# A change to a kernel

A Trainium2 kernel in Tile. Each change is traced through the code before it is run; then its result is given, and at the end why.

## The inputs

From the reference program:

~~~python
D_MODEL = 1024
BATCH = 1
SEQ = 256
DEPTH = 2
GRID_W = 64
CTX_LEN = 256
N_MOD = 9
D_FF = 2816
N_BRANCH = 4
BRANCH_WIDTH = D_MODEL // 2
GLA_HEADS = 4
GLA_DV = BRANCH_WIDTH // GLA_HEADS
GLA_DK = GLA_DV // 2
GLA_RANK = 16
GLA_NORMALIZER = 16.0
GLA_CHUNK = 64
SGU_GROUPS = 4
SGU_GC = BRANCH_WIDTH // SGU_GROUPS
SGU_CHUNK = 128
FNET_GROUPS = 4
FNET_GC = BRANCH_WIDTH // FNET_GROUPS
CONV_TAPS = 3
EPS = 1e-6
IN_SIZES = (GLA_HEADS * GLA_DK, GLA_HEADS * GLA_DK, BRANCH_WIDTH, BRANCH_WIDTH, 2 * GLA_RANK,
            BRANCH_WIDTH, BRANCH_WIDTH, BRANCH_WIDTH, BRANCH_WIDTH, BRANCH_WIDTH, BRANCH_WIDTH)
COL_Q = GLA_HEADS * GLA_DK
COL_K = 2 * GLA_HEADS * GLA_DK
COL_V = COL_K + BRANCH_WIDTH
COL_R = COL_V + BRANCH_WIDTH
COL_A = COL_R + 2 * GLA_RANK
IN_WIDTH = COL_A + 6 * BRANCH_WIDTH
kernel_name = 'hybrid_gla_sgu_fnet_conv_dit_block'
_drawn_inputs = setup_inputs
def setup_inputs(seed: int = 0) -> dict:
    key = jax.random.key(seed)
    ks = jax.random.split(key, 22)
    def nrm(k, shape, scale):
        return scale * jax.random.normal(k, shape, jnp.float32)
    return {
        'x': nrm(ks[0], (BATCH, SEQ, D_MODEL), 1.0),
        'c': nrm(ks[1], (BATCH, D_MODEL), 1.0),
        'ctx': nrm(ks[2], (BATCH, CTX_LEN, D_MODEL), 1.0),
        'c_ctx': nrm(ks[3], (D_MODEL,), 1.0),
        'w_ada': nrm(ks[4], (DEPTH, D_MODEL, N_MOD * D_MODEL), 0.5 * D_MODEL ** -0.5),
        'b_ada': nrm(ks[5], (DEPTH, N_MOD * D_MODEL), 0.02),
        'g_norm': 1.0 + nrm(ks[6], (DEPTH, 3, D_MODEL), 0.05),
        'w_ff1': nrm(ks[7], (DEPTH, 2, D_MODEL, D_FF), D_MODEL ** -0.5),
        'w_ff3': nrm(ks[8], (DEPTH, 2, D_MODEL, D_FF), D_MODEL ** -0.5),
        'w_ff2': nrm(ks[9], (DEPTH, 2, D_FF, D_MODEL), D_FF ** -0.5),
        'w_in': nrm(ks[10], (DEPTH, D_MODEL, IN_WIDTH), D_MODEL ** -0.5),
        'w_gla_a2': nrm(ks[11], (DEPTH, 2, GLA_RANK, GLA_HEADS * GLA_DK), GLA_RANK ** -0.5),
        'b_gla_a2': 2.0 + nrm(ks[12], (DEPTH, 2, GLA_HEADS * GLA_DK), 0.1),
        'g_gla_norm': 1.0 + nrm(ks[13], (DEPTH, GLA_HEADS, GLA_DV), 0.05),
        'w_sgu': nrm(ks[14], (DEPTH, SGU_GROUPS, SGU_CHUNK, SGU_CHUNK), 0.5 * SGU_CHUNK ** -0.5),
        'b_sgu': 1.0 + nrm(ks[15], (DEPTH, SGU_GROUPS, SGU_CHUNK), 0.1),
        'w_conv': nrm(ks[16], (DEPTH, CONV_TAPS, BRANCH_WIDTH), CONV_TAPS ** -0.5),
        'w_branch': nrm(ks[17], (DEPTH, N_BRANCH, BRANCH_WIDTH, D_MODEL), BRANCH_WIDTH ** -0.5),
        'w_gate': nrm(ks[18], (DEPTH, N_BRANCH, D_MODEL, D_MODEL), D_MODEL ** -0.5),
        'b_gate': nrm(ks[19], (DEPTH, N_BRANCH, D_MODEL), 0.02),
        'w_out': nrm(ks[20], (DEPTH, D_MODEL, D_MODEL), D_MODEL ** -0.5),
        'g_final': 1.0 + nrm(ks[21], (D_MODEL,), 0.05),
    }
def setup_inputs(seed=0):
    import zlib
    import numpy as np
    out = dict(_drawn_inputs(seed))
    spreads = {}
    factors = {'b_gla_a2': 53.184, 'g_gla_norm': 7.203, 'b_gate': 8.0, 'w_gla_a2': 8.0, 'b_sgu': 2.702}
    for name, (base, spread) in spreads.items():
        noise = np.random.default_rng([zlib.crc32(name.encode()), seed]).standard_normal(out[name].shape)
        drawn = base * np.exp(spread * noise) if base else spread * noise
        out[name] = jnp.asarray(drawn.astype(out[name].dtype))
    for name, factor in factors.items():
        out[name] = (out[name] * factor).astype(out[name].dtype)
    return out
~~~

## The kernel

This version passes the check below. Parts that the changes do not touch are left out, as marked.

~~~python
from contextlib import ExitStack
import concourse.bass as bass
import concourse.tile as tile
from concourse import mybir
from concourse._compat import with_exitstack
F32 = mybir.dt.float32
F32R = mybir.dt.float32r
U8 = mybir.dt.uint8
AF = mybir.ActivationFunctionType
ALU = mybir.AluOpType
D = 1024
KT = 8
FT = 22
PARTS = [(0, 8), (8, 8), (16, 6)]
LAT = (0, 256)
CTX = (256, 256)
BOTH = (0, 512)
EPS = 1e-6
HOLD = 4
DPOOL = 1
TPOOL = (3, 1)
RING = 4
RAW = 4
EVERY = (30 * 512, 36 * 256)
ADA_TAGS = ["gx", "gy", "gf", "gq", "gk", "ga"]
class _Unit:
    def __init__(self, chunks, fn, seven=False):
        self.chunks = chunks
        self.fn = fn
        self.seven = seven
        self.slots = 3 if seven else sum(kind == "w" for kind, *_ in chunks)
class _Program:
    CAP = {"w": RAW, "ada": 2, "ada0": 6}
    def __init__(self, nc, pool):
        self.nc, self.pool = nc, pool
        self.units = []
        self.side = []
        self.nada = 0
        self.limit = RING
        self.work, self.every = 0, 0
    def add(self, chunks, fn, seven=False):
        self.units.append(_Unit(chunks, fn, seven))
    def fetch(self, spec):
# ... lines 44 to 46 left out
        if kind == "w":
            raw = pool.tile([128, 1024], F32, tag="raw", name="raw", bufs=RAW)
        else:
# ... lines 50 to 52 left out
            raw = pool.tile([128, 1024], F32, tag=tag, name="ada_raw")
        nc.sync.dma_start(out=raw[:, :n], in_=src)
        return raw, n
    def split(self, raw, n, hi=None, lo=None, eng=None, later=False):
        nc, pool = self.nc, self.pool
        if hi is None:
            hi = pool.tile([128, 1024], F32R, tag="whi", name="whi", bufs=RING)
            lo = pool.tile([128, 1024], F32R, tag="wlo", name="wlo", bufs=RING)
        nc.scalar.copy(hi[:, :n], raw[:, :n])
        def low():
            (eng or nc.vector).tensor_tensor(lo[:, :n], raw[:, :n], hi[:, :n].bitcast(F32), ALU.subtract)
# ... lines 64 to 68 left out
    def flush(self):
        if self.hold_lows:
            return
        for low in self.lows:
            low()
        self.lows = []
    def sums(self, raws):
        a, b = raws
        lo, hi = slice(0, 512), slice(512, 1024)
        t = self.pool.tile([128, 2, 512], F32, tag="Sa", name="t12")
        tt = self.nc.gpsimd.tensor_tensor
        tt(t[:, 0, :], b[:, lo], a[:, lo], ALU.subtract)
        tt(t[:, 1, :], b[:, hi], t[:, 0, :], ALU.subtract)
        tt(b[:, lo], b[:, hi], b[:, lo], ALU.subtract)
        return t
    def sum4(self, t12, a):
        t = self.pool.tile([128, 512], F32, tag="Sb", name="t4")
        self.nc.gpsimd.tensor_tensor(t, a[:, 512:1024], t12[:, 1, :], ALU.subtract)
        return t
    def tick(self, force=False):
        if not force and self.work < self.every:
            return
        self.work = 0
        while self.side:
            try:
                next(self.side[0])
                return
            except StopIteration:
                self.side.pop(0)
    def drain(self):
        while self.side:
            self.tick(True)
    def steps(self):
        out, f, late = [], 0, []
        for ui, u in enumerate(self.units):
            if not u.chunks:
                continue
# ... lines 106 to 110 left out
            else:
                ws = [(ui, kind, (f + i,)) for i, (kind, *_) in enumerate(u.chunks) if kind == "w"]
                if ws:
                    out += late + ws
                    late = []
            f += n
        return out
    def fetch_ahead(self, need):
        for ada, lst in ((False, self.wlist), (True, self.alist)):
            while lst:
                f = lst[0]
                uj, spec = self.flat[f]
                kind = spec[0]
                if uj > need and self.fetched[kind] >= self.CAP[kind]:
                    break
                if kind == "w" and self.fetched[kind] >= RAW:
                    break
                if ada and self.wlist and uj > max(need, self.flat[self.wlist[0]][0]):
                    break
                self.fetched[kind] += 1
                self.raws[f] = self.fetch(spec)
                lst.pop(0)
    def ahead(self, need=-1):
        while True:
            self.fetch_ahead(need)
            if self.ns >= len(self.todo):
                return
            uj, kind, fs = self.todo[self.ns]
            if self.raws[fs[-1]] is None or kind == "sums" and self.nosums:
                return
            r = [self.raws[f] for f in fs]
# ... lines 142 to 145 left out
            if kind == "w":
                self.fetched["w"] -= 1
                t = self.split(*r[0], eng=self.nc.gpsimd if len(self.flat[fs[0]][1]) > 2 else None)
            elif kind == "sums":
                self.t[uj] = self.sums([x[0] for x in r])
                t = None
            elif kind == "B":
                t = self.split(r[0][0], 1024, later=True)
# ... lines 154 to 160 left out
            elif kind == "T4":
# ... lines 162 to 164 left out
                w4 = [self.pool.tile([128, 512], F32R, tag=n, name=n) for n in ("wsgu", "bsgu")]
                t = self.split(self.t4.pop(uj), 512, *w4, eng=self.nc.gpsimd)
            if t is not None:
                self.got.setdefault(uj, []).append(t)
            self.ns += 1
    def release(self):
        self.held -= 1
        self.freed += 1
        self.flush()
        self.ahead()
    def run(self):
        self.flat = [(ui, s) for ui, u in enumerate(self.units) for s in u.chunks]
        self.todo = self.steps()
        self.wlist = [i for i, (_, s) in enumerate(self.flat) if s[0] != "ada"]
        self.alist = [i for i, (_, s) in enumerate(self.flat) if s[0] == "ada"]
        self.raws = [None] * len(self.flat)
        self.got, self.ns, self.held = {}, 0, 0
        self.lows, self.hold_lows, self.nosums = [], False, True
        self.t, self.t4, self.held4 = {}, {}, False
        self.fetched = dict.fromkeys(self.CAP, 0)
        f = 0
        for ui, u in enumerate(self.units):
            self.flush()
            self.ahead(ui)
            if any(t[0] == ui for t in self.todo[max(self.ns - 2, 0):self.ns]):
                self.flush()
            self.freed = 0
            u.fn(*self.got.pop(ui, []), *[self.raws[f + i][0] for i, (kind, *_) in enumerate(u.chunks) if kind != "w"])
            f += len(u.chunks)
            self.held -= u.slots - self.freed
            if u.seven:
                self.held4 = False
            for kind, *_ in u.chunks:
                if kind != "w":
                    self.fetched[kind] -= 1
@with_exitstack
def kernel_body(ctx: ExitStack, tc: tile.TileContext, I, out: bass.AP):
    nc = tc.nc
    V, S, G, T = nc.vector, nc.scalar, nc.gpsimd, nc.tensor
    cp = ctx.enter_context(tc.tile_pool(name="const", bufs=1))
    pool = ctx.enter_context(tc.tile_pool(name="work", bufs=1))
    ps = ctx.enter_context(tc.tile_pool(name="ps", bufs=1, space=bass.MemoryType.PSUM))
    dr = ctx.enter_context(tc.tile_pool(name="dr", bufs=1, space=bass.MemoryType.DRAM))
    P = _Program(nc, pool)
    def mm_ps(name="mm"):
        return ps.tile([128, 512], F32, tag="mm", name=name, bufs=5)
    def sm_ps(name="sm"):
        return ps.tile([128, 512], F32, tag="sm", name=name, bufs=3)
    def tmp(name="tmp"):
        return pool.tile([128, 512], F32, tag="tmp", name=name, bufs=5)
    def const(name, shape, eng=S):
        t = cp.tile(shape, F32, tag=name, name=name)
        eng.dma_start(out=t, in_=I[name])
        return t
    x = pool.tile([128, KT, 512], F32, tag="x", name="x")
# ... lines 220 to 223 left out
    ones = cp.tile([128, 128], F32, tag="ones", name="ones")
    V.memset(ones, 1.0)
    mhalf = cp.tile([128, 16], F32, tag="mhalf", name="mhalf")
    V.memset(mhalf, -0.5)
    cond = cp.tile([128, KT, 32], F32, tag="cond", name="cond")
# ... lines 229 to 232 left out
    K_ = {}
    def late_consts():
        load_cond()
        K_["qscale"] = const("qscale", [128, 1], nc.sync)
        K_["bgla"] = const("bgla", [128, 2, 4], nc.sync)
        K_["ggla"] = const("ggla", [128, 2, 4], nc.sync)
        K_["bgate"] = const("bgate", [128, 2, 4, KT], nc.sync)
        K_["wconv"] = const("wconv", [128, 2, 3, 4], nc.sync)
        K_["gfin"] = const("gfin", [128, KT], nc.sync)
    def load_masks():
        maskf = pool.tile([128, 7, 128], F32, tag="gk", name="maskf")
        nc.sync.dma_start(out=maskf, in_=I["masks"])
        K_["masks"] = cp.tile([128, 7, 128], U8, tag="masks", name="masks")
        G.tensor_copy(K_["masks"], maskf)
    mods = [cp.tile([128, 72, 2], F32, tag=f"mods{l}", name=f"mods{l}") for l in range(2)]
    ada = {}
    def finish_mod(l, m, ns):
        dst = mods[l][:, 8 * m:8 * m + 8, 0:ns]
        if m in (1, 4, 7):
            g = gnorm[:, 3 * l + m // 3, :]
            V.scalar_tensor_tensor(dst, dst, 1.0, g.unsqueeze(2).to_broadcast([128, KT, ns]), ALU.add, ALU.mult)
        elif m in (2, 8):
            V.tensor_scalar(dst, dst, 0.5, None, ALU.mult)
    def ada_first(m, kt):
        def fn(raw):
            if kt == 0:
                ada["ps"] = sm_ps("ada")
            acc = ada["ps"]
            for j in range(4):
                T.matmul(acc[32 * j:32 * j + 32, 0:256], lhsT=cond[:, kt, :],
                         rhs=raw[:, 256 * j:256 * j + 256], start=(kt == 0), stop=(kt == KT - 1))
            if kt == KT - 1:
                ev = tmp("ada_ev")[:, 0:256]
                S.copy(ev, acc[:, 0:256])
                tr = sm_ps("ada_t")
                for u in range(2):
                    T.transpose(tr[:, 128 * u:128 * u + 128], ev[:, 128 * u:128 * u + 128], ident)
                V.tensor_tensor(
                    mods[0][:, 8 * m:8 * m + 8, :].rearrange("p (j u) v -> p u j v", u=2),
                    tr[:, 0:256].rearrange("p (u j w) -> p u j w", u=2, j=4)[:, :, :, 0:2],
                    bada[:, 0, 8 * m:8 * m + 8].rearrange("p (j u) -> p u j", u=2).unsqueeze(3)
                    .to_broadcast([128, 2, 4, 2]),
                    ALU.add,
                )
                finish_mod(0, m, 2)
        return [("ada0", I["wada0"][kt * 128:(kt + 1) * 128, m * 1024:(m + 1) * 1024])], fn
    def load_cond():
        ada["c"] = [pool.tile([128, 1024], F32, tag=t, name="condb") for t in ("gf", "gq")]
        for i, t in enumerate(ada["c"]):
            S.dma_start(out=t, in_=I["condb"][:, i, :])
    def silu_cond():
        for t in ada["c"]:
            S.activation(out=t, in_=t, func=AF.Silu)
    def ada_unit(l, m, d, mixer):
        ns = 1 if l == 1 and m > 4 else 2
        def q(t):
            return t.rearrange("p (k s i) -> p k s i", k=4, s=2)
        def fn(raw):
            for st in range(ns):
                if st == ns - 1:
                    o = q(raw)
                elif mixer:
                    o = q(pool.tile([128, 1024], F32, tag="Sa", name="junk"))
                else:
                    o = half(st8["hl"][:, 0:4, :], 1)
                V.scalar_tensor_tensor(o, q(raw), 1.0, q(ada["c"][st]),
                                       ALU.mult, ALU.mult, accum_out=mods[l][:, 8 * m + d, st:st + 1])
            if d == KT - 1:
                dst = mods[l][:, 8 * m:8 * m + 8, 0:ns]
                V.tensor_tensor(dst, dst, bada[:, l, 8 * m:8 * m + 8].unsqueeze(2).to_broadcast([128, KT, ns]), ALU.add)
                finish_mod(l, m, ns)
        return [("ada", I["wadaT"][9 * l + m - 2, d])], fn
    def mod(l, m, d, st):
        return mods[l][:, 8 * m + d, st:st + 1]
    def w3(w, nk=KT):
        return w.rearrange("p (k c) -> p k c", c=128)
    def passes(acc, c, w, rhs, k0, nk, first, last, mode="all"):
        c0, cw = c
        hi, lo = w3(w[0]), w3(w[1])
# ... lines 312 to 328 left out
    def hsrc(k):
        return st8["hh"][:, k, :], st8["hl"][:, k, :]
    def split(dst_hi, dst_lo, src, c=BOTH):
        a, b = c[0], c[0] + c[1]
        S.copy(dst_hi[:, a:b], src[:, a:b])
        V.tensor_tensor(dst_lo[:, a:b], src[:, a:b], dst_hi[:, a:b].bitcast(F32), ALU.subtract)
    def gpair(name):
        return (pool.tile([128, 2, 512], F32R, tag="ghi", name=name + "h", bufs=4),
                pool.tile([128, 2, 512], F32R, tag="glo", name=name + "l", bufs=4))
    pairs = {}
    def gtile(name, i):
        if i % 2 == 0:
            pairs[name] = gpair(name)
        h, l = pairs[name]
        return h[:, i % 2, :], l[:, i % 2, :]
    def new_sq():
        st8["sq"] = pool.tile([128, 512], F32, tag="sq", name="sq", bufs=1)
        st8["sq7"] = pool.tile([128, 512], F32, tag="a2", name="sq7", bufs=1)
    def add_sq(d, c, eng=G):
        a, b = c[0], c[0] + c[1]
        x, sq = st8["x"], st8["sq"]
        if d == 0:
            S.activation(out=sq[:, a:b], in_=x[:, d, a:b], func=AF.Square)
            return
        if d == KT - 1:
            S.activation(out=st8["sq7"][:, a:b], in_=x[:, d, a:b], func=AF.Square)
            return
        t = tmp("sqt")
        S.activation(out=t[:, a:b], in_=x[:, d, a:b], func=AF.Square)
        eng.tensor_tensor(sq[:, a:b], sq[:, a:b], t[:, a:b], ALU.add)
    def new_h():
        st8["hh"] = pool.tile([128, KT, 512], F32R, tag="hh", name="hh", bufs=1)
        st8["hl"] = pool.tile([128, KT, 512], F32R, tag="hl", name="hl", bufs=1)
    class Norm:
        def __init__(self, l, m, keep=False):
            self.l, self.m, self.keep = l, m, keep
            self.p, self.t, self.r, self.ready = {}, {}, None, set()
        def ms(self, c):
            c0 = c[0]
            p = self.p[c] = sm_ps("ms")
            for u in range(2):
                for i, sq in enumerate((st8["sq"], st8["sq7"])):
                    T.matmul(p[:, u:u + 1], lhsT=sq[:, c0 + 128 * u:c0 + 128 * u + 128],
                             rhs=ones[:, 0:1], start=(i == 0), stop=(i == 1))
            ms = self.r = pool.tile([128, 16], F32, tag="ms", name="ms", bufs=2)
            V.tensor_scalar(ms[:, 0:2], p[:, 0:2], 1.0 / D, EPS, ALU.mult, ALU.add)
            G.tensor_tensor(ms[:, 2:4], ms[:, 0:2], mhalf[:, 0:2], ALU.pow)
        def diag(self):
            ms = self.r
            dg = self.dg = tmp("dg")[:, 0:256].rearrange("p (u i) -> p u i", u=2)
            V.tensor_tensor(dg, ident.unsqueeze(1).to_broadcast([128, 2, 128]),
                            ms[:, 2:4].unsqueeze(2).to_broadcast([128, 2, 128]), ALU.mult)
        def bc(self, c):
            T.matmul(self.p[c][:, 256:512], lhsT=ones, rhs=self.dg.rearrange("p u i -> p (u i)"),
                     start=True, stop=True)
            return self.p[c][:, 256:512]
        def scaled(self, c):
            l, m, st = self.l, self.m, c[0] // 256
            a, b = c[0], c[0] + c[1]
            bc = self.bc(c)
            ts_ = self.t[c] = []
            for d in range(KT):
                if d % 2 == 0:
                    t2 = tmp("hn")
                t = t2[:, 256 * (d % 2):256 * (d % 2) + 256]
                V.scalar_tensor_tensor(t, st8["x"][:, d, a:b], mod(l, m + 1, d, st), bc, ALU.mult, ALU.mult)
                ts_.append(t)
        def high(self, c):
            l, m, st = self.l, self.m, c[0] // 256
            a, b = c[0], c[0] + c[1]
            if c not in self.t:
                self.scaled(c)
            self.ready.add(c)
            for d in range(KT):
                S.activation(out=st8["hh"][:, d, a:b], in_=self.t[c][d], func=AF.Identity,
                             bias=mod(l, m, d, st), scale=1.0)
# ... lines 405 to 417 left out
        def low_kept(self, c):
            l, m, st = self.l, self.m, c[0] // 256
            a, b = c[0], c[0] + c[1]
            if c == LAT:
                st8["h32"] = [pool.tile([128, 2, 512], F32, tag="ghi", name="h32", bufs=4) for _ in range(4)]
# ... lines 423 to 430 left out
    def half(t, u):
        return t.rearrange("... (s u i) -> ... u s i", s=2, u=2)[(slice(None),) * (len(t.shape) - 1) + (u,)]
    def block_sums_12():
        v = pool.tile([128, 2, 4, 256], F32R, tag="v", name="s12h")
        m = pool.tile([128, 2, 4, 256], F32R, tag="m1", name="s12l")
        s3h, s3l = [pool.tile([128, 4, 256], F32R, tag=t, name=n) for t, n in (("gk", "s3h"), ("ga", "s3l"))]
        s4 = pool.tile([128, 2, 4, 256], F32R, tag="m0", name="s4")
# ... lines 438 to 447 left out
    def block_sums_34():
        for j in range(2):
            a11, a21, a12, a22 = hquarters(j)
            t3, t4 = tmp("ssum"), tmp("ssum")
            V.tensor_tensor(half2(t4), a12, half2(st8["s2"][j]), ALU.subtract)
            V.tensor_tensor(half2(t3), a11, a21, ALU.subtract)
            sum_split(3, j, t4, G)
            sum_split(2, j, t3, G)
    def hquarters(j):
        h32 = st8["h32"]
        return half(h32[j], 0), half(h32[j], 1), half(h32[j + 2], 0), half(h32[j + 2], 1)
    def half2(t):
        return t.rearrange("p (k s i) -> p k s i", k=2, s=2)
    def sum_split(i, j, t, eng):
        hi, lo = [x[:, 2 * j:2 * j + 2, :].rearrange("p k c -> p (k c)") for x in st8["S"][i]]
        S.copy(hi, t)
        eng.tensor_tensor(lo, t, hi.bitcast(F32), ALU.subtract)
    def hblock(u, kh):
        return [half(st8[n][:, 4 * kh:4 * kh + 4, :], u) for n in ("hh", "hl")]
    def sblock(i):
        return st8["S"][i - 1]
    def prod(acc, w, off, x):
        n = 0
        for k in range(4):
            hi, lo = [t[:, off + 128 * k:off + 128 * k + 128] for t in w]
            xh, xl = [t[:, k] for t in x]
            for a, b in ((hi, xh), (hi, xl), (lo, xh)):
                T.matmul(acc, lhsT=a, rhs=b, start=(n == 0), stop=(n == 11))
                n += 1
    def seven(wb, w12, w3b, w4, done):
# ... lines 478 to 500 left out
        done(1, tb)
    def pair_hi(accs, c, ws):
        sl = slice(c[0], c[0] + c[1])
        for k in range(KT):
            for part in range(2):
                for w, acc in zip(ws, accs):
                    T.matmul(acc[:, sl], lhsT=w3(w[part])[:, k, :], rhs=hsrc(k)[0][:, sl],
                             start=(k == 0 and part == 0), stop=False)
                    P.work += c[1]
    def head_group(ws, accs, streams, done):
        N = st8["norm"]
        def norm_ahead():
            N.ms(CTX)
            P.hold_lows = False
            P.flush()
            N.diag()
            N.low(LAT)
        for c in streams:
# ... lines 519 to 539 left out
            if N.keep and c == CTX:
                block_sums_12()
                block_sums_34()
            for i, (w, acc) in enumerate(zip(ws, accs)):
                passes(acc, c, w, hsrc, 0, KT, False, True, "lo")
                if c == streams[-1]:
                    P.release()
                    P.flush()
                done(i, c)
    def tail_group(ds_, ws, rhs, nk, streams, gate, after, nxt):
        N = st8["norm"] = nxt
        P.nosums = True
        for c in streams:
            for i, (d, w) in enumerate(zip(ds_, ws)):
                p = mm_ps()
                passes(p, c, w, rhs, 0, nk, True, True)
                if c == CTX and i == 0:
                    new_h()
                    N.ms(LAT)
# ... lines 559 to 571 left out
        if CTX not in streams:
            new_h()
            N.ms(LAT)
            N.diag()
            for _ in ds_:
                P.release()
    def residual(acc, d, c, gate):
        streams = [LAT, CTX] if c == BOTH else [c]
        x = st8["x"]
        for s in streams:
            a, b = s[0], s[0] + s[1]
            V.scalar_tensor_tensor(x[:, d, a:b], acc[:, a:b], gate(d, s[0] // 256), x[:, d, a:b],
                                   ALU.mult, ALU.add)
    def add_ffn(l, s, m, streams, after, weave, nxt):
# ... lines 586 to 588 left out
        def gate(d, st):
            return mod(l, m + 2, d, st)
        def glu(f, p1, p3):
            sg = tmp("sg")
            S.activation(out=sg[:, a:b], in_=p1[:, a:b], func=AF.Silu)
            g = tmp("g")
            V.tensor_tensor(g[:, a:b], sg[:, a:b], p3[:, a:b], ALU.mult)
            gs[f] = gtile("g", f)
            split(*gs[f], g, rng)
        def w(name, f):
            return ("w", I[name][l, s, f])
        def head(*ws):
            accs = [mm_ps() for _ in ws]
            def done(i, c):
                if c == streams[-1] and i % 2:
                    glu(i // 2, accs[i - 1], accs[i])
            head_group(ws, accs, streams, done)
        def up(f):
            def fn(w1, w3_):
                p1, p3 = mm_ps(), mm_ps()
                passes(p1, rng, w1, hsrc, 0, KT, True, True)
                P.release()
                passes(p3, rng, w3_, hsrc, 0, KT, True, True)
                glu(f, p1, p3)
            return fn
        def up_seven(f, name):
            def silu(u, t):
                S.activation(out=t, in_=t, func=AF.Silu)
                gs["u", u] = t
            def times(u, t):
                if u == 0:
                    gs["g"] = gh, gl = gpair("g")
                    for i in range(2):
                        gs[f + i] = gh[:, i, :], gl[:, i, :]
                gh, gl = gs["g"]
                x = gs["u", u]
                V.tensor_tensor(x, x, t, ALU.mult)
                q = x.rearrange("p (f s i) -> p f s i", f=2, s=2)
                S.copy(half(gh, u), q)
                V.tensor_tensor(half(gl, u), q, half(gh, u).bitcast(F32), ALU.subtract)
            def fn(*ws):
                seven(*ws, silu if name == "w1" else times)
            return fn
        def down(ds_, f0, nf, last):
            def fn(*ws):
                ps_ = [mm_ps() for _ in ds_]
                cuts = [(0, nf - 2), (nf - 2, 2)] if len(ds_) > 1 else [(0, nf)]
                for k0, n in cuts:
                    for w2, p in zip(ws, ps_):
                        passes(p, rng, w2, lambda k: gs[f0 + k0 + k], k0, n, k0 == 0, k0 + n == nf)
                        if k0 + n == nf:
                            P.release()
                for d, p in zip(ds_, ps_):
                    if l == 0 and f0 == 0 and d < HOLD:
                        gs["held"] = gs.get("held", []) + [(p, d)]
                        continue
                    for ph, dh in gs.pop("held", []):
                        residual(ph, dh, rng, gate)
                    residual(p, d, rng, gate)
                    if last:
                        add_sq(d, rng)
                        after(d, rng)
            return fn
        def tail(ds_, f0, nf):
            def fn(*ws):
                tail_group(ds_, ws, lambda k: gs[f0 + k], nf, streams, gate, after, nxt)
            return fn
        for pi, (f0, nf) in enumerate(PARTS):
            fs = list(range(f0, f0 + nf))
            if pi == 0:
                P.add([w(n, f) for f in (0, 1) for n in ("w1", "w3")], head)
                if l == 0 and s == 0:
                    P.add([], late_consts)
                weave("head")
                fs = fs[2:]
            if len(streams) == 2:
                for f in fs[::2]:
                    for n in ("w1", "w3"):
                        P.add([w(n, f), w(n, f + 1)], up_seven(f, n), seven=True)
                        if l == 0 and s == 0 and f == 2 and n == "w1":
                            P.add([], silu_cond)
                        weave("up0" if pi == 0 else "up")
            else:
                for f in fs:
                    P.add([w("w1", f), w("w3", f)], up(f))
                    weave("up0" if pi == 0 else "up")
            lastp = pi == len(PARTS) - 1
            if lastp and l == 0 and s == 0:
                P.add([], load_masks)
            def w2c(d):
                pl = ("pool",) if len(streams) == 2 and d >= DPOOL else ()
                return ("w", I["w2"][l, s, d][:, f0 * 128:(f0 + nf) * 128]) + pl
            nd = KT - 3 if lastp else KT
            if lastp:
                P.add([], new_sq)
            for ds_ in [(0, 1)] + [(d,) for d in range(2, nd)]:
                for _ in ds_[1:]:
                    weave(f"down{pi}")
                P.add([w2c(d) for d in ds_], down(ds_, f0, nf, lastp))
                weave(f"down{pi}")
            if lastp:
                P.add([w2c(d) for d in range(nd, KT)], tail(list(range(nd, KT)), f0, nf))
    def gla_stream(l, c, A, want_o):
        c0 = c[0]
        st = c0 // 256
        Wr, Wl, aT, a2, v = A["Wr"], A["Wl"], A["aT"], A["a2"], A["v"]
        X = pool.tile([128, 4, 256], F32, tag="gx", name="X")
        Y = pool.tile([128, 4, 256], F32, tag="gy", name="Y")
        F = pool.tile([128, 4, 256], F32, tag="gf", name="F")
        K = pool.tile([128, 4, 256], F32, tag="gk", name="K")
        tok = slice(c0, c0 + 256)
        lo_, hi_ = slice(0, 64), slice(64, 128)
        for hp in range(2):
            p = sm_ps("lg")
            for u in range(2):
                T.matmul(p[:, 256 * u:256 * u + 256], lhsT=a2[:, 2 * hp + u, :], rhs=aT[:, tok], start=True, stop=True)
# ... lines 705 to 722 left out
        if want_o:
            Q = pool.tile([128, 4, 256], F32, tag="gq", name="Q")
            M = pool.tile([128, 2, 4, 128], F32, tag="ga", name="A")
            G.memset(K, 0.0)
            for u in range(2):
                p = sm_ps("dg")
                t = slice(c0 + 128 * u, c0 + 128 * u + 128)
                for h in range(4):
# ... lines 731 to 733 left out
        def blk(t, H):
            return t.rearrange("p h (n s i) -> p h n s i", s=2, i=H)
        for lev in range(7):
            H = 1 << lev
            NB = 256 // (2 * H)
            Xb, Yb, Fb = blk(X, H), blk(Y, H), blk(F, H)
            if want_o:
# ... lines 741 to 746 left out
                G.tensor_tensor(Kb[hi_, :, :, 1], Wrb[hi_, :, :, 1], Xb[hi_, :, :, 1], ALU.mult)
            def upd(dst, side, other):
                Fv = F.rearrange("p h (n s i) -> p (h n) s i", s=2, i=H)
                dv = dst.rearrange("p h (n s i) -> p (h n) s i", s=2, i=H)
                V.tensor_tensor(dv[:, :, side], dv[:, :, side],
                                Fv[:, :, other, H - 1:H].to_broadcast([128, 4 * NB, H]), ALU.mult)
# ... lines 753 to 772 left out
        def tot(u, rows):
            return F[rows, :, 128 * u + 127:128 * u + 128].to_broadcast([64, 4, 128])
        def state(name):
            if name == "Sf":
                return pool.tile([128, 4, 128], F32, tag="Sb", name="Sf")
            if "S" not in A:
                A["S"] = pool.tile([128, 2, 4, 128], F32, tag="Sa", name="S01")
            return A["S"][:, int(name[1])]
# ... lines 781 to 823 left out
        for u, Su in ((0, S0), (1, S1)):
# ... lines 825 to 831 left out
            ms = pool.tile([128, 16], F32, tag="ms", name="oms", bufs=2)
# ... lines 833 to 838 left out
    def gla_all(l, A, want_ctx):
        yield from gla_stream(l, CTX, A, want_ctx)
        yield
        yield from gla_stream(l, LAT, A, True)
    def add_mixer(l, both, after, weave, nxt):
# ... lines 844 to 847 left out
        A = {}
        br = {}
        def wT(i):
            return ("w", I["winT"][l, i])
        def evac_qk(acc, h, c):
            s = slice(c[0], c[0] + c[1])
            S.activation(out=A["Wr"][:, h, s], in_=acc[:, s], func=AF.Identity, scale=K_["qscale"][:, 0:1])
            V.tensor_copy(A["Wl"][0:64, h, s], acc[64:128, s])
            V.tensor_scalar(A["Wl"][64:128, h, s], acc[0:64, s], 0.125, None, ALU.mult)
        def head(*ws):
            accs = [mm_ps() for _ in ws]
            def done(i, c):
                if c == CTX:
                    if i == 0:
                        W = pool.tile([128, KT, 512], F32, tag="x", name="W")
                        A["Wr"], A["Wl"] = W[:, 0:4, :], W[:, 4:8, :]
                    evac_qk(accs[i], i, BOTH)
            head_group(ws, accs, streams, done)
        P.add([wT(h) for h in range(4)], head)
        def proj_a(w):
            p = mm_ps()
            passes(p, BOTH, w, hsrc, 0, KT, True, True)
            A["aT"] = pool.tile([128, 512], F32, tag="sq", name="aT", bufs=1)
            S.copy(A["aT"], p)
            A["a2"] = a2 = pool.tile([128, 4, 128], F32, tag="a2", name="a2")
            S.dma_start(out=a2, in_=I["a2"][l])
            A["wsgu"] = pool.tile([128, 4, 128], F32, tag="wsgu", name="wsgu")
            S.dma_start(out=A["wsgu"], in_=I["wsgu"][l])
            A["bsgu"] = pool.tile([128, 4, 128], F32, tag="bsgu", name="bsgu")
            S.dma_start(out=A["bsgu"], in_=I["bsgu"][l])
        P.add([wT(4)], proj_a)
        def natural(dst_key, tag, shape, which, ch, nt, done, each=None):
            def fn(wa, wb):
                if ch == 0:
                    A[dst_key] = pool.tile(shape, F32, tag=tag, name=dst_key)
                dst = A[dst_key]
                for tt in range(nt):
                    p = mm_ps()
                    ops = []
                    for k in range(KT):
                        w = wa if k < 4 else wb
                        wh = w[0].rearrange("p (k c) -> p k c", c=256)[:, k % 4, :]
                        wl = w[1].rearrange("p (k c) -> p k c", c=256)[:, k % 4, :]
                        ts_ = slice(128 * tt, 128 * tt + 128)
                        xh, xl = st8["hh"][:, k, ts_], st8["hl"][:, k, ts_]
                        ops += [(xh, wh), (xh, wl), (xl, wh)]
                    for i, (x_, w_) in enumerate(ops):
                        T.matmul(p[:, 0:256], lhsT=x_, rhs=w_, start=(i == 0), stop=(i == len(ops) - 1))
                        P.work += 256
                        if i % 3 == 2:
                            P.tick()
                    S.copy(dst[:, tt, 256 * ch:256 * ch + 256], p[:, 0:256])
                    if each:
                        each(ch, tt)
                done()
            return [("w", I["winN"][l, which, ch, kh]) for kh in range(2)], fn
        def start_gla():
            P.work, P.every = 0, EVERY[l]
            P.side.append(gla_all(l, A, both))
        P.add(*natural("v", "v", [128, 4, 512], 0, 0, 4, lambda: None))
        P.add(*natural("v", "v", [128, 4, 512], 0, 1, 4, start_gla))
        def stats(ch, tt):
            if ch == 0 and tt == 0:
                A["bst"] = pool.tile([128, 16, 6], F32, tag="bst", name="bst")
                A["bag"] = pool.tile([128, 16, 2], F32, tag="bag", name="bag")
            for g in (2 * ch, 2 * ch + 1):
                i = 4 * tt + g
                V.bn_stats(A["bst"][:, i, :], A["z"][:, tt, 128 * g:128 * g + 128])
                V.bn_aggr(A["bag"][:, i, :], A["bst"][:, i, :])
        def spread():
            n = 4 * ntt
            A["rs"] = pool.tile([128, 16], F32, tag="lnr", name="lnr")
            V.tensor_scalar(A["rs"][:, 0:n], A["bag"][:, 0:n, 1], EPS, None, ALU.add)
            G.tensor_tensor(A["rs"][:, 0:n], A["rs"][:, 0:n], mhalf[:, 0:n], ALU.pow)
        def whiten(g):
            for tt in range(ntt):
                i = 4 * tt + g
                zs = A["z"][:, tt, 128 * g:128 * g + 128]
                V.tensor_scalar(zs, zs, A["bag"][:, i, 0:1], A["rs"][:, i:i + 1], ALU.subtract, ALU.mult)
# ... lines 927 to 929 left out
            def fn(w):
                p = mm_ps()
                passes(p, rng, w, hsrc, 0, KT, True, True)
                P.release()
                if g < 2:
                    four2(g + 2)
                if g == 0:
                    four1(3)
                q = sm_ps("sgu")
                for tt in range(ntt):
                    T.matmul(q[:, 128 * tt:128 * tt + 128], lhsT=A["z"][:, tt, 128 * g:128 * g + 128],
                             rhs=A["wsgu"][:, g, :], start=True, stop=True)
                t = tmp("sgu")
                V.tensor_tensor(t[:, a:b].rearrange("p (n i) -> p n i", i=128),
                                q[:, a:b].rearrange("p (n i) -> p n i", i=128),
                                A["bsgu"][:, g, :].unsqueeze(1).to_broadcast([128, ntt, 128]), ALU.add)
                V.tensor_tensor(t[:, a:b], t[:, a:b], p[:, a:b], ALU.mult)
                br[1, g] = gtile("b1", g)
                split(*br[1, g], t, rng)
            return fn
        four = {}
        def load_four():
            f = pool.tile([128, 5, 256], F32, tag="m1", name="four")
            for n, t in (("cs128", f[:, 0, :]), ("c256", f[:, 1:3, :]), ("s256", f[:, 3:5, :])):
                S.dma_start(out=t, in_=I[n])
                K_[n] = t
        def four1(g):
            pts = []
            for s in range(ntt // 2):
                q = sm_ps("f1")
                for u in range(2):
                    T.matmul(q[:, 256 * u:256 * u + 256],
                             lhsT=four[g][:, 256 * s + 128 * u:256 * s + 128 * u + 128],
                             rhs=K_["cs128"], start=True, stop=True)
                pt = tmp("f1")
                S.copy(pt, q)
                pts.append(pt)
            four[g] = pts
        def four2(g):
            br[2, g] = bh, bl = gtile("b2", g)
            q = sm_ps("f2")
            for s in range(ntt // 2):
                for u in range(2):
                    T.matmul(q[:, 256 * s:256 * s + 256], lhsT=four[g][s][:, 256 * u:256 * u + 128],
                             rhs=K_["c256"][:, u, :], start=(u == 0), stop=False)
                    T.matmul(q[:, 256 * s:256 * s + 256], lhsT=four[g][s][:, 256 * u + 128:256 * u + 256],
                             rhs=K_["s256"][:, u, :], start=False, stop=(u == 1))
            split(bh, bl, q, rng)
        def proj_fn(g):
            def fn(w):
                p = mm_ps()
                passes(p, rng, w, hsrc, 0, KT, True, True)
                f = four[g] = tmp("f")
                S.copy(f[:, a:b], p[:, a:b])
                if g > 1:
                    four2(g - 2)
                if g > 0:
                    four1(g - 1)
                whiten(g)
            return fn
        P.add([], load_four)
        for g in range(4):
            P.add([wT(13 + g)], proj_fn(g))
        for g in range(4):
            P.add([wT(9 + g)], proj_su(g))
        def proj_conv(t_):
            def fn(wc, wx, wb):
                pc = mm_ps()
                passes(pc, rng, wc, hsrc, 0, KT, True, True)
                cc = tmp("cc")
                S.copy(cc[:, a:b], pc[:, a:b])
                P.release()
                px = mm_ps()
                passes(px, rng, wx, hsrc, 0, KT, True, True)
                P.release()
                z = tmp("z")
                V.tensor_tensor(z[:, a:b], cc[:, a:b], px[:, a:b], ALU.mult)
                y = tmp("y")
                def tap(i):
                    return K_["wconv"][:, l, i, t_:t_ + 1]
                V.tensor_scalar(y[:, a:b], z[:, a:b], tap(1), None, ALU.mult)
                rows = [(z[:, 0:256].rearrange("p (r w) -> p r w", w=64), y[:, 0:256].rearrange("p (r w) -> p r w", w=64), 64)]
                if both:
                    rows.append((z[:, 256:512].unsqueeze(1), y[:, 256:512].unsqueeze(1), 256))
                for zr, yr, n in rows:
                    V.scalar_tensor_tensor(yr[:, :, 1:n], zr[:, :, 0:n - 1], tap(0), yr[:, :, 1:n], ALU.mult, ALU.add)
                    V.scalar_tensor_tensor(yr[:, :, 0:n - 1], zr[:, :, 1:n], tap(2), yr[:, :, 0:n - 1], ALU.mult, ALU.add)
                pb = mm_ps()
                passes(pb, rng, wb, hsrc, 0, KT, True, True)
                P.release()
                V.tensor_tensor(y[:, a:b], y[:, a:b], pb[:, a:b], ALU.mult)
                br[3, t_] = gtile("b3", t_)
                split(*br[3, t_], y, rng)
            return fn
        def term(k, dp, first, last):
            def fn(wg0, wg1, wb):
                if first and dp == 0:
                    A["m"] = [pool.tile([128, 4, 512], F32, tag=f"m{i}", name=f"m{i}") for i in range(2)]
                m = [A["m"][i // 4][:, i % 4, :] for i in range(KT)]
                sg = []
                for u, wg in ((0, wg0), (1, wg1)):
                    p = mm_ps()
                    passes(p, rng, wg, hsrc, 0, KT, True, True)
                    P.release()
                    t = tmp("sig")
                    S.activation(out=t[:, a:b], in_=p[:, a:b], func=AF.Sigmoid,
                                 bias=K_["bgate"][:, l, k, 2 * dp + u:2 * dp + u + 1], scale=1.0)
                    sg.append(t)
                for u in range(2):
                    d = 2 * dp + u
                    p = mm_ps()
                    passes(p, rng, wb, lambda kk: br[k, kk], 4 * u, 4, True, True)
                    if u:
                        P.release()
                    if first:
                        V.tensor_tensor(m[d][:, a:b], sg[u][:, a:b], p[:, a:b], ALU.mult)
                        continue
                    V.tensor_tensor(sg[u][:, a:b], sg[u][:, a:b], p[:, a:b], ALU.mult)
                    if last:
                        V.tensor_tensor(m[d][:, a:b], m[d][:, a:b], sg[u][:, a:b], ALU.add)
                        if d < 4:
                            A["mh", d] = gtile("m", d)
                        else:
                            if d == 4:
                                A["mhi"] = pool.tile([128, 4, 512], F32R, tag="v", name="mhi")
                                A["mlo0"] = pool.tile([128, 2, 512], F32R, tag="gk", name="mlo0")
                                A["mlo1"] = pool.tile([128, 2, 512], F32R, tag="ga", name="mlo1")
                            A["mh", d] = (A["mhi"][:, d - 4, :], A["mlo0" if d < 6 else "mlo1"][:, d % 2, :])
                        split(*A["mh", d], m[d], rng)
                    else:
                        G.tensor_tensor(m[d][:, a:b], m[d][:, a:b], sg[u][:, a:b], ALU.add)
            return fn
        def add_terms(k, first=False, last=False, each=lambda: None):
            for dp in range(4):
                pl = [("pool",) if last and i < TPOOL[l] else () for i in range(3)]
                P.add([("w", I["wgate"][l, k, 2 * dp]) + pl[0], ("w", I["wgate"][l, k, 2 * dp + 1]) + pl[1],
                       ("w", I["wbranch"][l, k, dp]) + pl[2]], term(k, dp, first, last))
                each()
        add_terms(1, first=True)
        for t_ in range(4):
            P.add([wT(21 + t_), wT(25 + t_), wT(17 + t_)], proj_conv(t_))
        add_terms(2)
        def proj_r(h):
            def fn(w):
                if h == 0:
                    P.drain()
                p = mm_ps()
                passes(p, rng, w, hsrc, 0, KT, True, True)
                P.release()
                q = sm_ps("oT")
                for tt in range(ntt):
                    T.transpose(q[:, 128 * tt:128 * tt + 128], A["Wr"][:, h, 128 * tt:128 * tt + 128], ident)
                t = tmp("rs")
                S.activation(out=t[:, a:b], in_=p[:, a:b], func=AF.Sigmoid)
                V.scalar_tensor_tensor(t[:, a:b], p[:, a:b], K_["ggla"][:, l, h:h + 1], t[:, a:b], ALU.mult, ALU.mult)
                V.tensor_tensor(t[:, a:b], t[:, a:b], q[:, a:b], ALU.mult)
                br[0, h] = gtile("b0", h)
                split(*br[0, h], t, rng)
                if h == 3:
                    x = pool.tile([128, KT, 512], F32, tag="x", name="x")
                    st8["x"] = x
                    for d in range(KT):
                        S.dma_start(out=x[:, d, a:b], in_=st8["xd"][:, d, a:b])
            return fn
        add_terms(3)
        for h in range(4):
            P.add([wT(5 + h)], proj_r(h))
            if h < 2:
                P.add([], (load_cond, silu_cond)[h])
            else:
                weave("r")
        add_terms(0, last=True, each=lambda: weave("term"))
        def gate(d, st):
            return mod(l, 5, d, st)
        def msrc(k):
            return A["mh", k]
        def wout(*ds_):
            def fn(*ws):
                ps_ = [mm_ps() for _ in ds_]
                for k0, nk in ((0, 6), (6, 2)) if len(ds_) > 1 else ((0, KT),):
                    for w, p in zip(ws, ps_):
                        passes(p, rng, w, lambda k: msrc(k0 + k), k0, nk, k0 == 0, k0 + nk == KT)
                        if k0 + nk == KT:
                            P.release()
                for d, p in zip(ds_, ps_):
                    residual(p, d, rng, gate)
                    add_sq(d, rng)
                    after(d, rng)
            return fn
        def wout_tail(ds_):
            def fn(*ws):
                tail_group(ds_, ws, msrc, KT, [LAT, CTX] if both else [LAT], gate, after, nxt)
            return fn
        P.add([], new_sq)
        P.add([("w", I["wout"][l, d]) for d in range(2)], wout(0, 1))
        weave("wout")
        for d in range(2, 5):
            P.add([("w", I["wout"][l, d])], wout(d))
            weave("wout")
        P.add([("w", I["wout"][l, d]) for d in range(5, 8)], wout_tail([5, 6, 7]))
    st8["x"] = x
    ada_list = [(l, m, d) for l in range(2) for m in range(9) for d in range(KT) if l or m > 1]
    pos, due, phase = [0], [0], [0]
    PHASES = [
        (32, dict(head=0, up0=0.5, up=0.25, down0=1.5, down1=1.5, down2=0.5)),
        (48, dict(r=1, term=2.5, wout=1)),
        (80, dict(head=0, up0=0.5, up=0.25, down0=1.5, down1=1.5, down2=0.5)),
        (112, dict(head=0, up0=0.5, up=0.25, down0=1.5, down1=1.5, down2=0.5)),
        (120, dict(r=1, term=1.5, wout=0)),
        (128, dict(head=2, up0=1, up=0, down0=0, down1=0, down2=0)),
    ]
    def weave(kind):
        if phase[0] == len(PHASES):
            return
        end, rate = PHASES[phase[0]]
        due[0] += rate[kind]
        while due[0] >= 1:
            due[0] -= 1
            if pos[0] < end:
                P.add(*ada_unit(*ada_list[pos[0]], phase[0] in (1, 4)))
                pos[0] += 1
    def phase_end():
        if phase[0] < len(PHASES):
            assert pos[0] == PHASES[phase[0]][0], (phase, pos)
            phase[0] += 1
            due[0] = 0
    def nothing(*_):
        pass
    def spill(d, c):
        a, b = c[0], c[0] + c[1]
        S.dma_start(out=st8["xd"][:, d, a:b], in_=st8["x"][:, d, a:b])
    def new_spill():
        st8["xd"] = dr.tile([128, KT, 512], F32, tag="xd", name="xd")
    def first():
        P.limit = 0
        new_sq()
        for d in range(KT):
            add_sq(d, BOTH, V)
        st8["norm"] = Norm(0, 0, keep=True)
        st8["start"] = True
        new_h()
    def first_norm():
        N = st8["norm"]
        N.ms(LAT)
        N.diag()
    P.add([], first)
    for m in (1, 0):
        for kt in range(KT):
            P.add(*ada_first(m, kt))
            if not m and kt == 3:
                P.add([], lambda: st8["norm"].scaled(LAT))
        if m:
            P.add([], first_norm)
    def started():
        P.limit = 1
        P.ahead()
        st8["norm"].high(LAT)
        P.limit = RING
    P.add([], started)
    for l in range(2):
        both = l == 0
        P.add([], new_spill)
        add_ffn(l, 0, 0, [LAT, CTX], spill, weave, Norm(l, 3))
        phase_end()
        add_mixer(l, both, nothing, weave, Norm(l, 6, keep=both))
        phase_end()
        add_ffn(l, 1, 6, [LAT, CTX] if both else [LAT], nothing, weave, Norm(1, 0, keep=both))
        phase_end()
    def final():
        N, x = st8["norm"], st8["x"]
        bc = N.bc(LAT)
        for d in range(KT):
            V.scalar_tensor_tensor(x[:, d, 0:256], x[:, d, 0:256], K_["gfin"][:, d:d + 1], bc, ALU.mult, ALU.mult)
            if d % 2:
                (nc.sync if d % 4 == 1 else S).dma_start(out=out[:, d - 1:d + 1, :], in_=x[:, d - 1:d + 1, 0:256])
    P.add([], final)
    P.run()
def _layout(inp):
    import numpy as np
    f = {k: np.asarray(v) for k, v in inp.items()}
    C = np.ascontiguousarray
    def ktiles(w):
        K, N = w.shape[-2:]
        lead = w.shape[:-2]
        w = w.reshape(lead + (K // 128, 128, N // 128, 128))
        n = len(lead)
        w = w.transpose(tuple(range(n)) + (n + 2, n + 1, n, n + 3))
        return C(w.reshape(lead + (N // 128, 128, K)))
    def chans(v):
        v = v.reshape(v.shape[:-1] + (-1, 128))
        return C(np.moveaxis(v, -1, 0))
# ... lines 1221 to 1228 left out
    o["wadaT"] = C(np.concatenate([f["w_ada"][0, :, 2048:], f["w_ada"][1]], axis=1).T.reshape(16, 8, 128, 1024))
    o["condb"] = C(np.broadcast_to(np.stack([f["c"][0], f["c_ctx"]])[None], (128, 2, 1024)))
    o["w1"], o["w3"], o["w2"] = ktiles(f["w_ff1"]), ktiles(f["w_ff3"]), ktiles(f["w_ff2"])
    w = f["w_in"]
# ... lines 1233 to 1254 left out
    o["wout"] = ktiles(f["w_out"])
# ... lines 1256 to 1268 left out
def kernel(**inputs):
# ... lines 1270 to 1274 left out
    arrays, I = {}, {}
    for name, a in lay.items():
        a = _np.ascontiguousarray(a)
        arrays[f"in_{name}_dram"] = a
        I[name] = nc.dram_tensor(f"in_{name}_dram", a.shape, mybir.dt.from_np(a.dtype), kind="ExternalInput").ap()
    out = nc.dram_tensor("out_0_dram", (128, KT, 256), F32, kind="ExternalOutput").ap()
# ... lines 1281 to 1287 left out
~~~

## The check

Each version is built for the chip and then run in the instruction-level simulator with its race detector on. The run must end, and the outputs must be finite and agree with the reference within bounds. A version can fail by a data race, a semaphore race, a deadlock, NaN or inf, wrong values, a read of memory that it has not written, or a refusal by the build. The simulator fills memory that was never written with NaN and refuses most reads of bytes that still belong to an earlier tile. Tile gives a tile its slot at its first write; tiles of one tag take their slots in the order in which the code first writes them, while other ready work may be reordered; a deadlock over slots is found when the kernel is built. The race detector takes semaphore waits and drains, with what follows from them, as order. Queue order serves between TensorE's matmuls and transposes, except in the row-tile case below; on another engine it does not order a compute instruction's write after an earlier compute instruction's read, whatever the distance. It also counts as data races, when nothing orders them, two engines on one PSUM bank and 32-partition quadrant, reads included; two matmuls from different row tiles of one tiling mode into one bank and quadrant; and two Pool instructions in which different Q7 cores both read or both write the same 16 partitions, the cores being counted from each operand's start partition. A wait on an engine's compute instruction covers its earlier compute instructions. Most reads of SBUF or PSUM bytes last written under another tensor's name are refused, padding included.

## Change 1, to the kernel above

~~~diff
--- before.py
+++ after.py
@@ -18,10 +18,11 @@
 EPS = 1e-6
 HOLD = 4
 DPOOL = 1
-TPOOL = (3, 1)
+TPOOL = (((0, 1, 2), (), (), ()), ((0,), (0,), (0,), ()))
+CPOOL = ((), (0,))
 RING = 4
 RAW = 4
-EVERY = (30 * 512, 36 * 256)
+EVERY = (28 * 512, 36 * 256)
 ADA_TAGS = ["gx", "gy", "gf", "gq", "gk", "ga"]
 class _Unit:
     def __init__(self, chunks, fn, seven=False):
@@ -124,6 +125,8 @@
                 if uj > need and self.fetched[kind] >= self.CAP[kind]:
                     break
                 if kind == "w" and self.fetched[kind] >= RAW:
+                    break
+                if ada and self.side:
                     break
                 if ada and self.wlist and uj > max(need, self.flat[self.wlist[0]][0]):
                     break
@@ -631,7 +634,7 @@
             return fn
         def down(ds_, f0, nf, last):
             def fn(*ws):
-                ps_ = [mm_ps() for _ in ds_]
+                ps_ = [sm_ps("dn") if l == 0 and f0 == 0 and d > HOLD else mm_ps() for d in ds_]
                 cuts = [(0, nf - 2), (nf - 2, 2)] if len(ds_) > 1 else [(0, nf)]
                 for k0, n in cuts:
                     for w2, p in zip(ws, ps_):
@@ -1059,15 +1062,16 @@
                     else:
                         G.tensor_tensor(m[d][:, a:b], m[d][:, a:b], sg[u][:, a:b], ALU.add)
             return fn
-        def add_terms(k, first=False, last=False, each=lambda: None):
+        def add_terms(k, first=False, last=False, each=lambda dp: None):
             for dp in range(4):
-                pl = [("pool",) if last and i < TPOOL[l] else () for i in range(3)]
+                pl = [("pool",) if i in TPOOL[l][k] else () for i in range(3)]
                 P.add([("w", I["wgate"][l, k, 2 * dp]) + pl[0], ("w", I["wgate"][l, k, 2 * dp + 1]) + pl[1],
                        ("w", I["wbranch"][l, k, dp]) + pl[2]], term(k, dp, first, last))
-                each()
+                each(dp)
         add_terms(1, first=True)
         for t_ in range(4):
-            P.add([wT(21 + t_), wT(25 + t_), wT(17 + t_)], proj_conv(t_))
+            ws = [wT(i + t_) + (("pool",) if n in CPOOL[l] else ()) for n, i in enumerate((21, 25, 17))]
+            P.add(ws, proj_conv(t_))
         add_terms(2)
         def proj_r(h):
             def fn(w):
@@ -1098,7 +1102,7 @@
                 P.add([], (load_cond, silu_cond)[h])
             else:
                 weave("r")
-        add_terms(0, last=True, each=lambda: weave("term"))
+        add_terms(0, last=True, each=lambda dp: weave(f"term{dp}"))
         def gate(d, st):
             return mod(l, 5, d, st)
         def msrc(k):
@@ -1132,10 +1136,10 @@
     pos, due, phase = [0], [0], [0]
     PHASES = [
         (32, dict(head=0, up0=0.5, up=0.25, down0=1.5, down1=1.5, down2=0.5)),
-        (48, dict(r=1, term=2.5, wout=1)),
+        (48, dict(r=1, term0=3, term1=4, term2=3, term3=0, wout=1)),
         (80, dict(head=0, up0=0.5, up=0.25, down0=1.5, down1=1.5, down2=0.5)),
         (112, dict(head=0, up0=0.5, up=0.25, down0=1.5, down1=1.5, down2=0.5)),
-        (120, dict(r=1, term=1.5, wout=0)),
+        (120, dict(r=1, term0=1.5, term1=1.5, term2=1.5, term3=1.5, wout=0)),
         (128, dict(head=2, up0=1, up=0, down0=0, down1=0, down2=0)),
     ]
     def weave(kind):
~~~

### Trace

1. The diff, hunk by hunk.
 - `TPOOL` becomes nested by layer and branch. `CPOOL` is new. `EVERY[0]` drops from 30*512 to 28*512. No tile shape changes.
 - `fetch_ahead` gains `if ada and self.side: break`, which touches only when the "ada" raw tiles are DMAed.
 - `down` takes PSUM from tag "sm" (3 banks) instead of "mm" (5 banks) for l == 0, f0 == 0, d > 4.
 - `add_terms` picks "pool" by `i in TPOOL[l][k]`, and `each` now takes `dp`.
 - The conv units may tag chunk 0 as "pool" (layer 1 only), so the `wlo` subtraction moves to GpSimd.
 - `weave` keys become term0..term3, and the two mixer rows of `PHASES` are rewritten.

2. Indexing. `TPOOL[0]` has four entries, `(0,1,2)` at k=0 and empty at k=1..3. `TPOOL[1]` has `(0,)` at k=0, 1, 2 and empty at k=3. The calls are `add_terms(1)`, `(2)`, `(3)`, `(0)`, each for l in 0, 1, so every index exists. For layer 0 the old rule gave pool on k=0 for i < 3, the same set. For layer 1 the old set was k=0, i=0, so the additions are gate chunk 0 of k=1 and k=2. `CPOOL[0]` is empty and `CPOOL[1]` is `(0,)`.

3. Chunk shape. `wT(i + t_) + (("pool",) if n in CPOOL[l] else ())` gives `("w", ap, "pool")`, the same three-tuple that `w2c` builds. The consumer is `eng=self.nc.gpsimd if len(self.flat[fs[0]][1]) > 2 else None`. `_Unit` and `run` unpack `kind, *_`, which accepts length three. The `fetch` header is left out, but `w2c` already sends it this form. Chunk order (21, 25, 17) still matches `fn(wc, wx, wb)`.

4. Is the moved subtraction legal on GpSimd? Its operands `lo`, `raw` and `hi` are all SBUF tiles of tags wlo, raw and whi, so the ban on PSUM for GpSimd, stated in the Trainium skill's "PSUM — Partial Sum Buffer", is not met. The F32R output of a GpSimd subtract is what `w2c`'s chunks already produce. `hi` is written by `nc.scalar.copy` under the same tile name before `low()`, and `raw` by the sync DMA. Tile supplies those waits.

5. Neighbours on the Pool queue. In layer 1 the new `lo` operations run while `gla_stream` emits GpSimd work such as `Kb[hi_...]`, which starts at partition 64, where the core count is shifted against a 128-partition instruction. Could two cores clash on the same 16 partitions? The new instruction reads `raw` and `whi` and writes `wlo`; the printed GLA line reads `Wr` and `X` and writes `K`. No tile is common, but this clash goes by partitions, not by tiles. A recycled slot of raw, whi or wlo is only ever used by full 128-partition instructions, so among those core k meets its own 16 partitions; against the `Kb[hi_...]` line, which starts at partition 64, different cores can meet, and that pair needs an order between the two. The printed `G.tensor_tensor(m[d]...)` of k=2 and k=3 is also full-height and sits in the same span of the program. Some of the `gla_stream` Pool lines are left out.

6. Can the Pool queue block itself? The `lo` write waits for a `wlo` slot whose readers are matmuls. For chunk 0 of `proj_conv`, `P.release()` follows `passes(pc, ...)`, so `ahead` issues a later split only after the matmuls that free the slot have been traced. Every such wait points backwards in trace order. GLA work on GpSimd traced before the split likewise waits only backwards. No cycle is built from the printed lines; the slot test itself (lines 142 to 145) is left out.

7. The ada gate. `self.side` is filled by `start_gla`, after the second "v" unit. While it is non-empty, no "ada" chunk is fetched, even with `need` equal to the unit itself. If such a unit ran then, `self.raws[f + i][0]` would index None. Which ada units lie in that span? After `start_gla` come the two "z" units (left out), load_four, four proj_fn, four proj_su, terms 1, conv, terms 2, terms 3, and `proj_r(0)`. `each` defaults to `lambda dp: None` for those terms, so nothing is woven. The first weave is `weave("r")` for h=2. `proj_r(0)` calls `P.drain()` first, which loops `while self.side` until `self.side.pop(0)` empties it. Its `P.release()` then calls `ahead`, and by the ada unit itself `self.ahead(ui)` fetches with need = ui and an empty side. The None case does not arise. "ada0" chunks sit in `wlist` and pass ungated.

8. Tag order for the delayed ada tiles. The tag choice (lines 50 to 52) is left out; names come from `ADA_TAGS`, shared with X, Y and the rest. Delaying the fetch places the first write after all GLA tiles are traced, so any slot wait is on GLA readers already traced. The order among ada chunks is unchanged, as `alist` is popped from the front.

9. Weave totals. Phase 1 must take pos 32 to 48. `r` fires for h=2, 3: 2. Terms: 3+4+3+0 = 10. `wout` fires once after (0,1) and for d=2, 3, 4: 4. The sum is 16, so the assert holds and `due` stays integral. Phase 4: 2 + 4*1.5 + 0 = 8, from 112 to 120. The FFN rows keep their keys and never receive a term key; mixers run exactly at phases 1 and 4.

10. Are the modulations ready? Units 32..47 are m=6 and m=7 of layer 0. They end before `wout_tail`, whose `nxt` is `Norm(0, 6)` and needs exactly these. The count before `wout` is 12, as with 2.5 per term. Layer 0's mixer ada units put `junk` in Sa, after the drain, when the GLA's S01 readers are already traced.

11. PSUM in `down`. Trip for l=0, f0=0: unit (0,1) takes two mm tiles, held; d=2 and d=3 are held, four in all. d=4 is not greater than HOLD, so it takes the fifth mm bank; then `gs.pop("held", [])` emits the residuals of 0..3 and `residual(p, d)` of 4. d=5, 6, 7 take the three sm banks. Each is [128, 512] F32, 2048 bytes, one bank, the same shape as mm; 5+3 = 8 banks as before.

12. Who else holds sm there? `Norm.ms` put `p[c]` in sm, and `bc` writes columns 256:512 of it; its readers are traced by the end of `head_group`, before any down unit (parts of that function are left out). `ada_unit` uses no PSUM. So dn 5..7 wait only on earlier readers. Each dn tile is opened with `k0 == 0` as first, covering all of BOTH, then read by two VectorE operations in `residual` right after; nothing is held. A later sm user waits for those reads through the tag.

13. `EVERY[0]` of 14336 against 15360 makes ticks slightly denser. A tick only advances the generator; ticks fall inside `passes` or `natural`, where any GLA tile waits on earlier traced readers. Could a live "tmp" set be exceeded? In proj_fn(g) about three tmps are live across `passes`: `four[g-1]` is one and `four[g-2]` is two, leaving two of five. Those positions already receive ticks at 30*512. The exact yields are left out, so a small risk over slots stays here.

14. Values. The lo part is the same fp32 subtraction on another engine, and PSUM sums keep their order. The reordered ada units compute the same sums.

15. Weighing. No certain fault was found. The riskiest new access is the layer 1 Pool split running beside GLA's Pool work. Next is the ada gate, closed by `P.drain()` ahead of the first woven unit. The residual risk is a slot deadlock from the shifted ticks or the sm banks. The forecast is a pass.

Verdict before the run: it passes the check (chance of passing: 88 in 100).

### Result

The version passed the check.

## Why change 1 passed

A near version deadlocked:

~~~text
DeadlockException: Deadlock detected!
Tile ada_raw_7396 (needed by I-7397, InstDMACopy from kernel.py::54) is waiting for a slot of tag 'gy' of pool 'work' (bufs=1); all of that tag's slots are held by Y_6442.
If the tiles on a line above must be live at the same time, raise bufs= for their tag or give some of them another tag.
  line 1281, in kernel: with tile.TileContext(nc) as tc:
~~~

From that version to this one (the hunks that bear on the fault; 4 others are left out):

~~~diff
--- before.py
+++ after.py
@@ -19,8 +19,9 @@
 HOLD = 4
 DPOOL = 1
-TPOOL = (3, 1)
+TPOOL = (((0, 1, 2), (), (), ()), ((0,), (0,), (0,), ()))
+CPOOL = ((), (0,))
 RING = 4
 RAW = 4
-EVERY = (30 * 512, 36 * 256)
+EVERY = (28 * 512, 36 * 256)
 ADA_TAGS = ["gx", "gy", "gf", "gq", "gk", "ga"]
 class _Unit:
@@ -125,4 +126,6 @@
                     break
                 if kind == "w" and self.fetched[kind] >= RAW:
+                    break
+                if ada and self.side:
                     break
                 if ada and self.wlist and uj > max(need, self.flat[self.wlist[0]][0]):
@@ -1133,8 +1137,8 @@
     PHASES = [
         (32, dict(head=0, up0=0.5, up=0.25, down0=1.5, down1=1.5, down2=0.5)),
-        (56, dict(r=2, term=4, wout=1)),
-        (80, dict(head=0, up0=0, up=0.25, down0=1.25, down1=1.25, down2=0.5)),
+        (48, dict(r=1, term0=3, term1=4, term2=3, term3=0, wout=1)),
+        (80, dict(head=0, up0=0.5, up=0.25, down0=1.5, down1=1.5, down2=0.5)),
         (112, dict(head=0, up0=0.5, up=0.25, down0=1.5, down1=1.5, down2=0.5)),
-        (120, dict(r=1, term=1.5, wout=0)),
+        (120, dict(r=1, term0=1.5, term1=1.5, term2=1.5, term3=1.5, wout=0)),
         (128, dict(head=2, up0=1, up=0, down0=0, down1=0, down2=0)),
     ]
~~~

The easiest break was an `ada` DMA traced while the GLA generator still had work to trace. Its raw tiles take tags that by the name come from `ADA_TAGS` (the choice is left out; the message shows `gy`), whose `"gx"`, `"gy"`, `"gf"` and `"gk"` are also the one-slot tags of `X`, `Y`, `F` and `K`.

`if ada and self.side: break` keeps it right. `self.side` is filled by `start_gla` and emptied at the latest by `P.drain()` in `proj_r(0)`, so no `ada` fetch in between is traced before the last access to `X`, `Y`, `F` and `K`. The first woven unit follows `proj_r(2)`, so its chunk is still fetched before it runs.

The near version lacks that break. Its message names `ada_raw_7396` waiting for `gy`, held by `Y_6442`. Weights run ahead of use, so the `wlist` test can admit an `ada` chunk before the drain. Likely, later sync-queue weight loads sat behind the blocked DMA, splits traced before the drain waited for them, and the remaining users of `Y` stood behind those splits. The message gives only the slot half.

The near version's `r=2` puts two ada units after `proj_r(2)`; the passing kernels have `r=1`. The earlier passing kernel had no gate, with `EVERY[0]` at 30 * 512 as in the near version, so `r=1` likely spared it; no run isolates this.

The message shows the slot held by `Y_6442`; that a slot stays held until its tile's accesses are done is Tile's rule, which the message does not spell out.

On a chip. No chip run of this version is shown, and a pass in the simulator leaves that open.

The trace in hindsight. Step 8 decided it: "Delaying the fetch places the first write after all GLA tiles are traced". Step 7 supplies the order, with `P.drain()` ahead of the first weave after `proj_r(2)`. Recounted: 2 + 10 + 4 = 16 and 2 + 6 = 8 ada units; mm and sm take 5 + 3 = 8 banks. Step 15 ranked the Pool split above this gate, though the gate guards the fault the near run shows. The pass settles, for the simulator, the doubts over the sm banks, the denser ticks and the Pool neighbours. Steps 3, 5, 6, 7, 8, 12 and 13 leaned on left-out lines: the `fetch` header and tag choice, GLA's Pool lines and yields, the slot test, the two "z" units, and part of `head_group`.

To carry over. When prefetched tiles share one-slot tags with a generator whose instructions are traced piecemeal, check that no prefetch into those tags is traced before the generator is drained.
